# A change to a kernel

A Trainium2 kernel in raw Bass. Each change is traced through the code before it is run; then its result is given, and at the end why.

## The inputs

From the reference program:

~~~python
D_MODEL = 1024
BATCH = 1
SEQ = 1024
DEPTH = 1
DEC_BATCH = 8
DEC_SEQ = 1
PAST_LEN = 1024
PAGE_SIZE = 128
N_META = 16
BLOCK = 128
FOX_HEADS = 8
FOX_DH = 64
FOX_W = FOX_HEADS * FOX_DH
GLA_HEADS = 4
GLA_DK = 64
GLA_DV = 128
GLA_K = GLA_HEADS * GLA_DK
GLA_V = GLA_HEADS * GLA_DV
GLA_RANK = 16
GLA_TAU = 16.0
D_FF = ((-(-8 * D_MODEL // 3) + 255) // 256) * 256
LN_EPS = 1e-5
NORM_EPS = 1e-6
NEG_INF = -1e30
ALPHA = (2.0 * DEPTH) ** 0.25
BETA = (8.0 * DEPTH) ** -0.25
IN_SPLITS = (FOX_W, FOX_W, FOX_W, FOX_HEADS, GLA_K, GLA_K, GLA_V, GLA_V, GLA_RANK, D_MODEL, D_MODEL)
N_IN = sum(IN_SPLITS)
kernel_name = 'fox_gla_hybrid_step'
_drawn_inputs = setup_inputs
def setup_inputs(seed: int = 0) -> dict:
    key = jax.random.key(seed)
    ks = jax.random.split(key, 24)
    n_pages = PAST_LEN // PAGE_SIZE
    n_used = DEC_BATCH * n_pages
    n_pool = n_used + max(1, n_used // 4)
    nrm = lambda k, shape, s: jax.random.normal(k, shape, jnp.float32) * s
    page_table = jax.random.permutation(ks[5], n_pool)[:n_used].reshape(DEC_BATCH, n_pages).astype(jnp.int32)
    return {
        'x_prompt': nrm(ks[0], (BATCH, SEQ, D_MODEL), 1.0),
        'x_sample': nrm(ks[1], (DEC_BATCH, DEC_SEQ, D_MODEL), 1.0),
        'cache_k': nrm(ks[2], (DEPTH, n_pool, PAGE_SIZE, FOX_HEADS, FOX_DH), 1.0),
        'cache_v': nrm(ks[3], (DEPTH, n_pool, PAGE_SIZE, FOX_HEADS, FOX_DH), 1.0),
        'cache_lf': jax.nn.log_sigmoid(nrm(ks[4], (DEPTH, n_pool, PAGE_SIZE, FOX_HEADS), 1.0)),
        'state_gla': nrm(ks[6], (DEPTH, DEC_BATCH, GLA_HEADS, GLA_DK, GLA_DV), 1.0),
        'page_table': page_table,
        'meta': nrm(ks[7], (N_META, D_MODEL), 1.0),
        'w_in': nrm(ks[8], (DEPTH, D_MODEL, N_IN), D_MODEL ** -0.5),
        'b_f': nrm(ks[9], (DEPTH, FOX_HEADS), 0.1),
        'w_a2': nrm(ks[10], (DEPTH, GLA_RANK, GLA_K), GLA_RANK ** -0.5),
        'b_a': nrm(ks[11], (DEPTH, GLA_K), 0.1),
        'gla_norm_g': 1.0 + nrm(ks[12], (DEPTH, GLA_DV), 0.1),
        'w_pa': nrm(ks[13], (DEPTH, FOX_W, D_MODEL), FOX_W ** -0.5),
        'w_pb': nrm(ks[14], (DEPTH, GLA_V, D_MODEL), GLA_V ** -0.5),
        'w_o': nrm(ks[15], (DEPTH, D_MODEL, D_MODEL), D_MODEL ** -0.5 * BETA),
        'ln1_g': 1.0 + nrm(ks[16], (DEPTH, D_MODEL), 0.1),
        'ln1_b': nrm(ks[17], (DEPTH, D_MODEL), 0.05),
        'w_gate': nrm(ks[18], (DEPTH, D_MODEL, D_FF), D_MODEL ** -0.5),
        'w_up': nrm(ks[19], (DEPTH, D_MODEL, D_FF), D_MODEL ** -0.5),
        'w_down': nrm(ks[20], (DEPTH, D_FF, D_MODEL), D_FF ** -0.5 * BETA),
        'ln2_g': 1.0 + nrm(ks[21], (DEPTH, D_MODEL), 0.1),
        'ln2_b': nrm(ks[22], (DEPTH, D_MODEL), 0.05),
    }
def setup_inputs(seed=0):
    import zlib
    import numpy as np
    out = dict(_drawn_inputs(seed))
    spreads = {}
    factors = {'gla_norm_g': 3.72}
    for name, (base, spread) in spreads.items():
        noise = np.random.default_rng([zlib.crc32(name.encode()), seed]).standard_normal(out[name].shape)
        drawn = base * np.exp(spread * noise) if base else spread * noise
        out[name] = jnp.asarray(drawn.astype(out[name].dtype))
    for name, factor in factors.items():
        out[name] = (out[name] * factor).astype(out[name].dtype)
    return out
~~~

## The kernel

This version passes the check below. Parts that the changes do not touch are left out, as marked.

~~~python
from contextlib import ExitStack
import numpy as np
import concourse.bass as bass
from concourse import mybir
F32 = mybir.dt.float32
F32R = mybir.dt.float32r
BF16 = mybir.dt.bfloat16
I32 = mybir.dt.int32
ALU = mybir.AluOpType
ACT = mybir.ActivationFunctionType
AX = mybir.AxisListType.X
P = 128
D = 1024
KT = D // P
META, SEQ, NB = 16, 1024, 8
TP = META + SEQ
T = TP + NB
NT = 9
TAIL = TP - 8 * P
CHUNKS = [(0, 352), (352, 352), (704, 344)]
FH, DH = 8, 64
FW = FH * DH
# ... lines 23 to 48 left out
def width(t):
    return P if t < 8 else TAIL
SEG = 384
SEGS = -(-TP // SEG)
PER_SEG = SEG // P
def steps_of_a_pair():
    out = []
    for s in range(SEGS):
        q0, q1 = SEG * s, min(SEG * (s + 1), TP)
# ... lines 58 to 62 left out
TILES = steps_of_a_pair()
STEPS = len(TILES)
SEG_END = [max(x for x in range(STEPS) if TILES[x][0] == s) for s in range(SEGS)]
def pieces(i):
    nk = min(P * (i + 1), TP)
# ... lines 68 to 74 left out
ST_BANKS, MIX_BANKS, ITEM_BANKS, RING_P = [3, 4], [2, 5], [0, 1], 2
# ... lines 76 to 98 left out
class Banks:
# ... lines 100 to 103 left out
    def end(self, times):
# ... lines 105 to 120 left out
Y_TILES = [(META + P * t, P) for t in range(4)] + [(TP, NB)] + [(META + P * t, P) for t in range(4, 8)]
POOL_SHIFTS = 3
def chunk_of(token):
    return next(c for c, (c0, cw) in enumerate(CHUNKS) if token < c0 + cw)
GATE_BANKS = [[4, 5, 6], [7, 4, 5], [6, 7, 4], [5, 6, 7]]
# ... lines 126 to 132 stand in the diff
    with es:
        sems = {}
        def sem(name):
            if name not in sems:
                sems[name] = es.enter_context(nc.semaphore(name))
            return sems[name]
# ... lines 139 to 141 left out
        psum = es.enter_context(nc.psum_tensor("psum", [P, 8, 512], F32))
# ... lines 143 to 163 left out
        ones = keep("ones", [P, P])
        onesr = keep("onesr", [DH + 2, P], F32R)
# ... lines 166 to 185 left out
        xlast = at_a()("xlast", [TAIL + NB, D])
        a, b = at_a(), at_b()
        fz, fe, lfT = a("fz", [FH, T]), a("fe", [FH, T]), a("lfT", [FH, T])
        negc, lones = b("negc", [FH, TP]), b("lones", [FH, TP])
# ... lines 190 to 198 left out
        pt = c("pt", [P, RING_P, 2, SEG])
        nmT = c("nmT", [DH + 2, 2, SEG], F32R)
        nmax, nms = c("nmax", [P, 2, 3, NT]), c("nms", [P, 2, NT, 2], F32R)
        negc_tok, lf_tok = c("negc_tok", [P, NT, FH]), c("lf_tok", [P, NT, FH])
        vT = nc.alloc_sbuf_tensor_at("vT", [P, T], F32, offset=R1)
        qk_even, qk_odd = region(GATED, HALF), region(OHB, HALF)
        qk = [[put(f"{x}{e}", [P, T], F32R) for x in ("qh", "ql", "kh", "kl")]
# ... lines 206 to 212 stand in the diff
        early = a("early", [P, P], BF16)
        rec = a("rec", [P, SEG])
        cb, k_tok, of = b("cb", [P, 2, TP]), b("k_tok", [P, NT, P]), b("of", [P, 2, SEG])
        SMALL = 32 * 80
        LFS = GATED - SMALL - 2048
        a, b, c = at_a(), at_b(), region(C_AFTER, LFS - C_AFTER)
        kv = [a("kv0", [P, NPAGE, FW]), b("kv1", [P, NPAGE, FW])]
        later_rows = c("later_rows", [P, P])
        ss = c("ss", [P, NB, NPAGE, FH])
        lfs = nc.alloc_sbuf_tensor_at("lfs", [P, NB, NPAGE, FH], F32, offset=LFS)
# ... lines 223 to 256 left out
        negc_dram = nc.dram_tensor("negc_scratch", [FH, TP], F32, kind="Internal").ap()
        alr_dram = nc.dram_tensor("alr_scratch", [RANK, T], F32, kind="Internal").ap()
        def bank(b):
            return psum[:, b, :]
# ... lines 261 to 282 left out
        def _(sp):
# ... lines 284 to 299 left out
            for t in range(NT):
                rows = P if t < 8 else TAIL + NB
# ... lines 302 to 308 left out
                else:
                    sp.dma_start(xlast[0:TAIL, :], IN["x_prompt"][0, SEQ - TAIL:SEQ, :])\
                        .then_inc(sem("x_loaded8"), 16)
                    sp.dma_start(xlast[TAIL:TAIL + NB, :], IN["x_sample"][:, 0, :])\
# ... lines 313 to 329 left out
            def spread(j, h):
                sp.dma_start(cb[:, h:h + 1, :], negc_dram[2 * j + h:2 * j + h + 1, :].partition_broadcast(P))\
# ... lines 332 to 350 left out
            def store_pair(j):
# ... lines 352 to 354 left out
                o = OUT["k_prompt"][0, 0].rearrange("t h d -> t (h d)")
                sp.dma_start(o[0:8 * P, P * j:P * j + P].rearrange("(t p) c -> p t c", p=P),
                             k_tok[:, 0:8, :]).then_inc(sem("kv_stored"), 16)
                sp.dma_start(o[8 * P:TP, P * j:P * j + P], k_tok[0:TAIL, 8, :])\
# ... lines 359 to 370 stand in the diff
                        panel_free(PAN_QKV + 3 * j + 3 + m)
                        columns((PAN_QKV + 3 * j + 3 + m) % RING, w_in, FW * m + P * j + P)
                    else:
# ... lines 374 to 385 left out
            sp.wait_ge(sem("kv_stored"), KV_STORES * 16 * 4)
# ... lines 387 to 444 left out
        def _(pool):
# ... lines 446 to 448 left out
            pool.memset(ones[:, :], 1.0).then_inc(made, 1)
# ... lines 450 to 454 left out
            pool.affine_select(out=tri[:, :], in_=ones[:, :], compare_op=ALU.is_ge, fill=0.0, base=0,
                               pattern=[[1, P]], channel_multiplier=-1).then_inc(made, 1)
            pool.wait_ge(made, 4)
            pool.affine_select(out=low[:, :], in_=ones[:, :], compare_op=ALU.is_gt, fill=0.0, base=0,
# ... lines 459 to 472 left out
            pool.tensor_copy(onesr[0:2, :], ones[0:2, :]).then_inc(made, 1)
            pool.tensor_copy(onesr[DH:DH + 2, :], ones[DH:DH + 2, :]).then_inc(made, 1)
# ... lines 475 to 492 left out
            for i, (t0, w) in enumerate(Y_TILES[:NT - 1]):
                pool.wait_ge(sem("y_centred"), i + 1)
                pool.tensor_tensor(ytok[0:w, i, :], ytok[0:w, i, :], gbc[0:w, 0, :], ALU.mult)\
# ... lines 496 to 501 left out
        def _(pe):
# ... lines 503 to 513 left out
            def job(p, slot, banks, ks, xs, release=True, before_chunk=None, half=None, after=None):
                if p is not None:
                    pe.wait_ge(sem("panel_split"), p + 1)
                for c, (c0, cw) in enumerate(CHUNKS):
# ... lines 518 to 522 left out
                    for n, k in enumerate(ks):
                        w = (wt(wh, slot, k), wt(wl, slot, k))
                        x = [h[:, xs[1][n], c0:c0 + cw] for h in xs[0]]
                        first = mm(out, w[0], x[0], start=(n == 0), stop=False)
                        if release and c == 0 and n == 0:
                            first.then_inc(sem("panel_used"), 1)
# ... lines 529 to 574 left out
            def turn(parts, banks, extra):
                for g, b in enumerate(banks):
                    take(b)
                    for t in range(4 * g, min(4 * g + 4, NT)):
                        w = width(t)
                        last = turned(psum[0:w, b, (t - 4 * g) * P:(t - 4 * g + 1) * P], parts,
                                      slice(t * P, t * P + w))
                    if g == 2:
                        for m, e in enumerate(extra):
                            last = turned(psum[0:NB, b, (m + 1) * P:(m + 2) * P], e, slice(TP, T))
# ... lines 585 to 602 left out
            def prepare(p):
                qh, ql, kh, kl = qk[p % 2]
                for u, (kind, g) in enumerate(UNITS):
# ... lines 606 to 616 left out
                    for t in range(4 * g, min(4 * g + 4, NT)):
                        w = width(t)
                        last = turned(psum[0:w, b, (t - 4 * g) * P:(t - 4 * g + 1) * P], parts,
                                      slice(t * P, t * P + w))
# ... lines 621 to 624 left out
                    if g == 2:
                        last = turned(psum[0:NB, b, P:2 * P], parts, slice(TP, T))
                        if kind == "kt":
                            yield
                            last = turned(psum[0:NB, b, 2 * P:3 * P], (qh, ql), slice(TP, T))
# ... lines 630 to 637 left out
            def scores(p, i, n, rows_before):
# ... lines 639 to 648 left out
                for h, b in enumerate(ITEM_BANKS):
                    rows = slice(DH * h, DH * h + DH)
# ... lines 651 to 657 left out
            def rows_of(p, s, pieces_before):
                items_free(pieces_before, SEGS * p + s)
                pe.wait_ge(sem("max_split"), SEGS * p + s + 1)
# ... lines 661 to 676 left out
            def tile_scores(g):
                j, x = divmod(g, STEPS)
                s, t, c0, n, first, _ = TILES[x]
                qh, ql, kh, kl = qk[j % 2]
                w, off, par = width(t), c0 % SEG, (SEGS * j + s) % 2
                if g > 0:
                    pe.wait_ge(sem("probs_ready"), 2 * g)
                if first:
                    pe.wait_ge(sem("rows_ready"), 2 * (SEGS * j + s + 1))
                keys, queries = slice(P * t, P * t + w), slice(c0, c0 + n)
                diagonal = c0 == P * t
                for a, b_, start in ((kh, qh, True), (kh, ql, False), (kl, qh, False)):
                    for h, b in enumerate(ST_BANKS):
                        rows = slice(DH * h, DH * h + DH)
                        mm(psum[0:w, b, 0:n], a[rows, keys], b_[rows, queries], start=start, stop=False)
                for h, b in enumerate(ST_BANKS):
                    rows = slice(DH * h, DH * h + 2)
                    last = mm(psum[0:w, b, 0:n], onesr[rows, 0:w], nmT[rows, par, off:off + n], start=False,
# ... lines 695 to 701 left out
            def mix(g):
                j, x = divmod(g, STEPS)
                s, t, c0, n, first, end = TILES[x]
                w, off = width(t), c0 % SEG
                if x == 0:
                    n6, n7 = unit_uses(j, len(UNITS))
                    pe.wait_ge(bank_free[6], n6)
                    pe.wait_ge(bank_free[7], n7)
# ... lines 710 to 718 stand in the diff
            filler = prepare(0)
            for g in range(-STEPS, 4 * STEPS + 1):
                j, x = divmod(g, STEPS)
# ... lines 722 to 730 left out
                maxima_at(j, x, 1)
                for _ in range(HALF_SLICE):
                    next(filler, None)
# ... lines 734 to 740 stand in the diff
                last = mm(bank(b), ident[0:NB, n:n + 1].to_broadcast([NB, P]), sq_tok[:, :], start=True,
                          stop=True)
                give(b, last)
# ... lines 744 to 749 left out
            last = mm(psum[:, 2, 0:64], ones[0:NB, :], dself[:, :, :].rearrange("a b h -> a (b h)"),
# ... lines 751 to 757 left out
            mm(bank(3), ones[:, :], flat(lfs), start=True, stop=False)
            mm(bank(3), later_rows[:, :], flat(lfp), start=False, stop=False)
            last = mm(psum[:, 3, :].rearrange("q (b p h) -> q b p h", b=NB, p=NPAGE), ones[0:NB, :],
# ... lines 761 to 771 left out
            last = mm(psum[:, 5, 0:64], ones[0:64, :], dmx[:, :], start=True, stop=True)
# ... lines 773 to 775 left out
            last = mm(bank(6), ones[:, :], flat(ss), start=True, stop=True)
# ... lines 777 to 786 left out
            def sample_outputs(n):
                settled(n % 2)
                for m in range(4):
                    last = mm(psum[:, 7, m * NB + n:m * NB + n + 1], own_v[n % 2][:, m * P:(m + 1) * P],
                              ones[0:FH, 0:1], start=True, stop=True)
# ... lines 792 to 797 left out
            for i in range(2):
# ... lines 799 to 833 left out
                def within(c):
                    n, b = width(c), 2 * (c % 2)
                    cols = slice(c * P, c * P + n)
# ... lines 837 to 839 left out
                    for h in range(2):
                        rows = slice(64 * h, 64 * h + 64)
                        last = mm(psum[0:n, b + h, 0:n], ke[rows, cols], qe[rows, cols],
# ... lines 843 to 869 left out
                for h in range(2):
                    rows = slice(64 * h, 64 * h + 64)
# ... lines 872 to 913 left out
            with pe.Fori(0, FGROUPS - 1) as g:
# ... lines 915 to 923 left out
                for c, (c0, cw) in enumerate(CHUNKS):
                    pe.wait_ge(sem("hidden_split"), 6 * g + 4 + c)
                    for m in range(KT):
# ... lines 927 to 929 left out
                        for k in range(2):
# ... lines 931 to 933 left out
                            first = mm(out, w[0], x[0], start=(k == 0), stop=False)
                            if (c, m, k) in ((0, 0, 0), (2, 4, 0)):
                                first.then_inc(sem("panel_used"), 1)
# ... lines 937 to 939 left out
                B.end(FGROUPS - 1)
# ... lines 941 to 962 left out
            for i, (t0, w) in enumerate(Y_TILES):
# ... lines 964 to 966 left out
                for m in range(2):
                    slot, out = (4 + m) % RING, psum[0:w, 2 * (i % 4) + m, :]
                    for k in range(2):
                        high, low_ = hh[:, k, t0:t0 + w], hl[:, k, t0:t0 + w]
                        part = slice(k * 512, (k + 1) * 512)
                        mm(out, high, wh[:, slot, part], start=(k == 0), stop=False)
                        mm(out, low_, wh[:, slot, part], start=False, stop=False)
                        last = mm(out, high, wl[:, slot, part], start=False, stop=(k == 1))
                last.then_inc(sem("y_made"), 1)
        @block.scalar
        def _(act):
# ... lines 978 to 981 left out
            def read(b, ins):
                ins.then_inc(bank_free[b], 1)
                B.use(b)
# ... lines 985 to 989 left out
            for n in range(2 * NT):
                t, g, b = n // 2, n % 2, XT_BANKS[n]
                rows = P if t < 8 else TAIL + NB
                filled(b)
                src = bank(b).rearrange("p (k c) -> p k c", k=4)[:, :, 0:rows]
                do(xh[:, 4 * g:4 * g + 4, t * P:t * P + rows], src, ACT.Copy).then_inc(sem("xh_ready"), 1)
# ... lines 996 to 998 left out
            for c, (c0, cw) in enumerate(CHUNKS):
# ... lines 1000 to 1002 left out
                do(alr_early[:, c0:c0 + cw], psum[ROW_ALR:ROW_ALR + RANK, c, 0:cw], ACT.Copy)\
# ... lines 1004 to 1020 left out
            act.dma_start(lf_out[8 * P:TP, :], lf_tok[0:TAIL, 8, :]).then_inc(sem("lf_stored"), 16)
            act.dma_start(OUT["lf_sample"][0, :, 0, :], slf[:, :]).then_inc(sem("lf_stored"), 16)
            def unit(p, u):
# ... lines 1024 to 1027 left out
                if kind in "qk":
                    filled(b)
                    do((qh if kind == "q" else kh)[:, c0:c0 + cw], psum[:, b, 0:cw], ACT.Copy,
                       scale=DH ** -0.5 if kind == "q" else 1.0).then_inc(sem("qk_high"), 1)
                    B.use(b)
                elif kind == "v":
                    filled(b)
                    if g == 2:
                        do(svT[:, p, :], psum[:, b, TP - c0:T - c0], ACT.Copy).then_inc(sem("svT_ready"), 1)
                        act.wait_ge(sem("svT_ready"), p + 1)
                    read(b, do(vT[:, c0:c0 + cw], psum[:, b, 0:cw], ACT.Copy))
                elif kind == "kt":
                    B.use(b)
                else:
                    v = vx[p % 2]
                    if g == 0 and p >= 2:
# ... lines 1044 to 1057 stand in the diff
                c0, cw = CHUNKS[c]
                filled(b)
                read(b, do(gated[:, m, c0:c0 + cw], psum[:, b, 0:cw], ACT.Copy))
            def row_copy(p, s):
                act.wait_ge(sem("rows_full"), SEGS * p + s + 1)
                n, par = min(SEG, TP - SEG * s), (SEGS * p + s) % 2
                for h, b in enumerate(ITEM_BANKS):
                    do(nmT[DH * h:DH * h + 2, par, 0:n], psum[0:2, b, 0:n], ACT.Copy)\
# ... lines 1066 to 1070 left out
            def probabilities(g):
# ... lines 1072 to 1075 left out
                if g >= RING_P:
                    act.wait_ge(sem("mixed_in"), g - RING_P + 1)
                for h, b in enumerate(ST_BANKS):
                    do(pt[0:w, g % RING_P, h, 0:n], psum[0:w, b, 0:n], ACT.Exp,
                       bias=negc_tok[0:w, t, 2 * j + h:2 * j + h + 1]).then_inc(sem("probs_ready"), 1)
            def mix_copy(j, s):
# ... lines 1082 to 1088 stand in the diff
            for g in range(-STEPS, 4 * STEPS + 1):
                j, x = divmod(g, STEPS)
                if 0 <= g < 4 * STEPS:
                    probabilities(g)
# ... lines 1093 to 1099 left out
                    for u in range(len(UNITS)):
                        if UNIT_DONE[u] == x:
                            unit(j + 1, u)
                elif j == 3:
# ... lines 1104 to 1110 stand in the diff
            act.dma_start(OUT["v_sample"][0, :, 0, :, :].rearrange("b h d -> b (h d)"), skv[32:32 + NB, :])\
                .then_inc(sem("skv_stored"), 16)
            act.dma_start(OUT["k_sample"][0, :, 0, :, :].rearrange("b h d -> b (h d)"), skv[0:NB, :])\
                .then_inc(sem("skv_stored"), 16)
            act.wait_ge(sem("o_done"), 1)
            act.wait_ge(sem("kv_stored"), KV_STORES * 16 * 4)
# ... lines 1117 to 1124 left out
            for c, (c0, cw) in enumerate(CHUNKS):
                b = GATE_BANKS[3][c]
                filled(b)
                read(b, do(gated[:, 3, c0:c0 + cw], psum[:, b, 0:cw], SILU))
# ... lines 1129 to 1140 left out
            for i in range(2):
# ... lines 1142 to 1153 left out
                do(eg[:, :], gx[:, TP:T], ACT.Exp, scale=1.0 / TAU).then_inc(sem("eg_ready"), 1)
                act.wait_ge(sem("gd_ready"), 2 * i + 2)
                do(gy[:, 0:TP], gx[:, 0:TP], ACT.Exp, scale=-1.0 / TAU).then_inc(sem("decays"), 1)
                act.wait_ge(sem("decays"), 3 * i + 1)
                do(gx[:, 0:TP], gx[:, 0:TP], ACT.Exp, scale=1.0 / TAU).then_inc(sem("decays"), 1)
# ... lines 1159 to 1161 left out
                for c, (c0, cw) in enumerate(CHUNKS):
                    filled(A3[c])
                    read(A3[c], do(gvT[:, c0:c0 + cw], psum[:, A3[c], 0:cw], ACT.Copy))
                for g, b in enumerate(G_KTURN):
                    filled(b)
                    if g < 2:
                        ins = do(ke_tok[:, 4 * g:4 * g + 4, :], bank(b).rearrange("p (t c) -> p t c", t=4),
                                 ACT.Copy)
                    else:
                        ins = do(ke_tok[0:TAIL, 8, :], psum[0:TAIL, b, 0:P], ACT.Copy)
                    read(b, ins)
                def values_turned(v):
                    for g, b in enumerate(G_VTURN[v]):
                        filled(b)
                        cols = slice(v * P, (v + 1) * P)
                        if g < 2:
                            ins = do(vb_tok[:, 4 * g:4 * g + 4, cols],
                                     bank(b).rearrange("p (t c) -> p t c", t=4), ACT.Copy)
                        else:
                            do(vs_tok[:, cols], psum[0:NB, b, P:2 * P], ACT.Copy).then_inc(sem("vs_ready"), 1)
                            ins = do(vb_tok[0:TAIL, 8, cols], psum[0:TAIL, b, 0:P], ACT.Copy)
                        read(b, ins)
# ... lines 1184 to 1186 left out
                for c, (c0, cw) in enumerate(CHUNKS):
                    b, full = v1[c]
                    act.wait_ge(bank_full[b], full)
                    do(gvT[:, c0:c0 + cw], psum[:, b, 0:cw], ACT.Copy).then_inc(bank_free[b], 1)
                values_turned(1)
                for c in range(NT + 1):
                    if c < NT:
                        skip([2 * (c % 2), 6 + c % 2])
                    if c > 0:
# ... lines 1196 to 1199 left out
                        do(go[:, :, q * P:q * P + n], src, ACT.Copy).then_inc(sem("go_ready"), 1)
                        read(b, do(gsq[:, :, q * P:q * P + n], src, ACT.Square))
# ... lines 1202 to 1204 left out
                do(go[:, :, TP:T], src, ACT.Copy).then_inc(sem("go_ready"), 1)
                read(G_OS, do(gsq[:, :, TP:T], src, ACT.Square))
                act.wait_ge(sem("state_ready"), NT * i + NT)
                for hh_ in range(2):
                    rows = slice(64 * hh_, 64 * hh_ + 64)
# ... lines 1210 to 1212 left out
                for hh_ in range(2):
                    rows = slice(64 * hh_, 64 * hh_ + 64)
# ... lines 1215 to 1217 left out
                for h in range(2):
                    for c, (c0, cw) in enumerate(CHUNKS):
                        b = (A3, B3)[h][c]
                        filled(b)
                        read(b, do(gsq[:, h, c0:c0 + cw], psum[:, b, 0:cw], ACT.Ln, scale=1.0 / GDV,
# ... lines 1223 to 1230 left out
            for h in range(GH):
                do(oh[:, 4 + h, :], gated[:, h, :], ACT.Copy).then_inc(sem("og_high"), 1)
            with act.Fori(0, KT) as m:
                B.loop(m, [2, 2, 2, 2, 2, 2, 0, 0])
                for c, (c0, cw) in enumerate(CHUNKS):
# ... lines 1236 to 1238 left out
                    read(A3[c], do(mixed[:, bass.ds(m, 1), c0:c0 + cw], psum[:, A3[c]:A3[c] + 1, 0:cw],
# ... lines 1240 to 1252 left out
            def norm(tag, eps_col, gain, shift, high):
# ... lines 1254 to 1262 left out
                def root(c):
# ... lines 1264 to 1268 left out
                    read(b, ins)
                def affine(c):
# ... lines 1271 to 1276 left out
                    if high:
                        for q in range(2):
                            act.wait_ge(sem(f"{tag}_aff"), KT * c + 4 * q + 4)
                            do(xh[:, 4 * q:4 * q + 4, c0:c0 + cw], mixed[:, 4 * q:4 * q + 4, c0:c0 + cw],
                               ACT.Copy).then_inc(sem("x1_high"), 1)
# ... lines 1282 to 1292 left out
            for k in range(KT):
                do(mixed[:, k, :], mixed[:, k, :], ACT.Copy, scale=ALPHA).then_inc(sem("y_scaled"), 1)
            def gate_act(u, c):
                c0, cw = CHUNKS[c]
                filled(A3[c])
                read(A3[c], do(sg[:, u, c0:c0 + cw], psum[:, A3[c], 0:cw], SILU))
            def hidden_high(g, u, c):
# ... lines 1300 to 1302 left out
                do(hh[:, u, c0:c0 + cw], hf[:, n % 2, 0:cw], ACT.Copy).then_inc(sem("hidden_high"), 1)
            with act.Fori(0, FGROUPS - 1) as g:
# ... lines 1305 to 1313 left out
                B.end(FGROUPS - 1)
            def y_copy(i):
                w = Y_TILES[i][1]
                act.wait_ge(sem("y_turned"), i + 1)
                do(ytok[0:w, i, :].rearrange("p (a c) -> p a c", a=2), psum[0:w, 6:8, :], ACT.Copy)\
# ... lines 1319 to 1348 left out
        def _(dve):
# ... lines 1350 to 1353 left out
            def read(b, ins):
                ins.then_inc(bank_free[b], 1)
                B.use(b)
# ... lines 1357 to 1362 left out
            def link(ins):
                chain[0] += 1
                ins.then_inc(sem("dve_steps"), 1)
                dve.wait_ge(sem("dve_steps"), chain[0])
            for n in range(2 * NT):
                t, g, b = n // 2, n % 2, XT_BANKS[n]
                rows = P if t < 8 else TAIL + NB
                dve.wait_ge(sem("xh_ready"), n + 1)
                src = bank(b).rearrange("p (k c) -> p k c", k=4)[:, :, 0:rows]
                cols = slice(t * P, t * P + rows)
                read(b, ve.tensor_tensor(xl[:, 4 * g:4 * g + 4, cols], src, f(xh[:, 4 * g:4 * g + 4, cols]),
                                         ALU.subtract))
            skip(A3)
            link(ve.memset(lones[:, :], 1.0))
            for b in range(8):
                settled(b)
            link(ve.memset(nmax[:, :, 1:3, :], 3e38))
            link(ve.memset(nmax[:, :, 0, :], 0.0))
            dve.wait_ge(sem("fz_ready"), 3)
            link(ve.tensor_scalar(lfT[:, :], fz[:, :], 0.0, None, ALU.min))
# ... lines 1383 to 1385 left out
            ve.tensor_tensor_scan(negc[:, :], lones[:, :], lfT[:, 0:TP], 0.0, ALU.mult, ALU.subtract)\
                .then_inc(sem("negc_ready"), 1)
            filled(3)
            ve.tensor_copy(slf[:, :], psum[0:NB, 3, NT * FH:(NT + 1) * FH]).then_inc(sem("slf_ready"), 1)
# ... lines 1390 to 1397 stand in the diff
            settled(4)
            dve.sem_inc(sem("negc_turned"), 1)
            def unit(p, u):
# ... lines 1401 to 1404 left out
                if kind in "qk":
# ... lines 1406 to 1408 left out
                    read(b, ve.scalar_tensor_tensor(
                        out=lower[:, c0:c0 + cw], in0=psum[:, b, 0:cw], scalar=DH ** -0.5 if kind == "q" else 1.0,
                        in1=f(high[:, c0:c0 + cw]), op0=ALU.mult, op1=ALU.subtract))
                elif kind == "kt":
                    if g == 0:
                        if p > 0:
                            dve.wait_ge(sem("kv_stored"), KV_STORES * 16 * p)
# ... lines 1416 to 1418 left out
                    if g < 2:
                        ins = ve.tensor_copy(k_tok[:, 4 * g:4 * g + 4, :],
                                             bank(b).rearrange("p (t c) -> p t c", t=4))
                    else:
# ... lines 1423 to 1427 left out
                        ins = ve.tensor_copy(k_tok[0:TAIL, 8, :], psum[0:TAIL, b, 0:P])
                    read(b, ins)
                else:
                    B.use(b)
            def maxima(p, i, n):
# ... lines 1433 to 1437 left out
                for h, b in enumerate(ITEM_BANKS):
                    s = psum[0:nq, b, 0:c1 - c0]
                    ve.tensor_tensor_reduce(out=s, in0=s, in1=cb[0:nq, h, c0:c1], scale=-1.0, scalar=3e38,
                                            op0=ALU.add, op1=ALU.min, accum_out=nmax[0:nq, h, n, i:i + 1])\
                        .then_inc(sem("scores_read"), 1)
            def max_split(p, s):
                i0 = PER_SEG * s
                blocks = slice(i0, i0 + PER_SEG)
# ... lines 1446 to 1448 left out
                for n in range(1, s + 1):
                    link(ve.tensor_tensor(whole, whole, nmax[:, :, n, blocks], ALU.min))
                if p > 0:
                    dve.wait_ge(sem("rows_full"), SEGS * (p - 1) + s + 1)
                ve.tensor_copy(nms[:, :, blocks, 0], whole).then_inc(sem("max_high"), 1)
                dve.wait_ge(sem("max_high"), SEGS * p + s + 1)
# ... lines 1455 to 1459 left out
                        maxima(p, i, n)
                        if i % PER_SEG == PER_SEG - 1 and n == len(pieces(i)) - 1:
                            max_split(p, i // PER_SEG)
# ... lines 1463 to 1476 stand in the diff
                if g >= 2:
                    j2, x2 = divmod(g - 2, STEPS)
                    if x2 in SEG_END:
# ... lines 1480 to 1483 left out
                        if UNIT_DONE[u] == x:
                            unit(j + 1, u)
                elif j == 3:
# ... lines 1487 to 1493 stand in the diff
                ve.tensor_tensor(ol[:, r, 0:TP], o32[:, r, 0:TP], f(oh[:, r, 0:TP]), ALU.subtract)\
                    .then_inc(sem("ol_ready"), 1)
            dve.wait_ge(sem("stok"), 8)
            link(ve.tensor_tensor(sqk[:, :], sq_tok[:, :], skv[0:NB, :], ALU.mult))
            link(ve.tensor_reduce(sself[:, :], sqk[:, :].rearrange("b (h d) -> b h d", d=DH), AX, ALU.add))
            def diagonal(src, n):
                ve.tensor_tensor(dself[:, :, :], src[:, :].unsqueeze(1).to_broadcast([NB, NB, FH]),
                                 ident[0:NB, 0:NB].unsqueeze(2).to_broadcast([NB, NB, FH]), ALU.mult)\
# ... lines 1502 to 1505 left out
            link(ve.memset(lfs[:, :, :, :], 0.0))
            for p in reversed(range(NPAGE - 1)):
                link(ve.tensor_tensor(lfs[:, :, p, :], lfs[:, :, p + 1, :], lfp[:, :, p + 1, :], ALU.add))
            ve.sem_inc(sem("lfs_ready"), 1)
            filled(2)
            read(2, ve.tensor_copy(sbc[:, :, :], psum[:, 2, 0:64].rearrange("q (b h) -> q b h", b=NB)))
            settled(2)
            diagonal(slf, 2)
            for n in range(NB):
# ... lines 1515 to 1518 left out
                read(b, ve.tensor_tensor(k, k, bank(b).unsqueeze(1).to_broadcast([P, NPAGE, FW]), ALU.mult))
                settled(b)
                ve.tensor_reduce(ss[:, n, :, :], k.rearrange("q p (h d) -> q p h d", d=DH), AX, ALU.add)\
# ... lines 1522 to 1526 left out
            read(3, ve.tensor_tensor(whole, whole, bank(3), ALU.add))
            settled(3)
            link(ve.tensor_reduce(mx[:, :, :], ss[:, :, :, :].rearrange("q b p h -> q b h p"), AX, ALU.max))
            ve.tensor_tensor(mx[:, :, :], mx[:, :, :], sbc[:, :, :], ALU.max).then_inc(sem("mx_ready"), 1)
            filled(4)
            read(4, ve.tensor_reduce(mcol[:, :], psum[0:64, 4, 0:P], AX, ALU.max))
            settled(4)
            ve.tensor_scalar(dmx[:, :], ident[0:64, 0:64], mcol[:, 0:1], None, ALU.mult)\
                .then_inc(sem("dmx_ready"), 1)
            filled(5)
            read(5, ve.tensor_copy(mbc[:, :, :], psum[:, 5, 0:64].rearrange("q (b h) -> q b h", b=NB)))
# ... lines 1538 to 1543 left out
            read(6, ve.tensor_reduce(den[:, :, :], bank(6).rearrange("q (b p h) -> q b h p", b=NB, p=NPAGE),
# ... lines 1545 to 1547 left out
            link(ve.tensor_tensor(den[:, :, :], den[:, :, :], spr[:, :, :], ALU.add))
            link(ve.reciprocal(den[:, :, :], den[:, :, :]))
            for n in range(NB):
# ... lines 1551 to 1554 left out
                read(b, ve.tensor_tensor(own_v[b][:, :].rearrange("h (g d) -> h g d", d=DH),
                                         psum[0:FH, b, :].rearrange("h (g d) -> h g d", d=DH),
                                         ident[0:FH, 0:FH].unsqueeze(2).to_broadcast([FH, FH, DH]), ALU.mult))
            dve.wait_ge(sem("svT_ready"), 4)
            filled(7)
            for hh_ in range(2):
                rows = slice(64 * hh_, 64 * hh_ + 64)
# ... lines 1562 to 1565 left out
                link(ve.tensor_tensor(o, own, svT[rows, :, :], ALU.mult))
                if hh_ == 0:
                    link(ve.tensor_tensor(o, po, o, ALU.add))
                else:
                    read(7, ve.tensor_tensor(o, po, o, ALU.add))
                    settled(7)
                link(ve.tensor_tensor(o, o, dd, ALU.mult))
            link(ve.tensor_copy(oh[:, 0:4, TP:T], onum[:, :, :]))
            ve.tensor_tensor(ol[:, 0:4, TP:T], onum[:, :, :], f(oh[:, 0:4, TP:T]), ALU.subtract)\
# ... lines 1575 to 1582 left out
            link(ve.memset(stp[:, :, :, :], 0.0))
            for i in range(2):
# ... lines 1585 to 1587 left out
                for c, b in enumerate(G_LG):
# ... lines 1589 to 1591 left out
                    read(b, ve.tensor_scalar(gx[:, c0:c0 + cw], psum[:, b, 0:cw], bai[:, 0:1], 0.0,
# ... lines 1593 to 1598 left out
                for c in range(NT):
                    cols = slice(c * P, c * P + width(c))
                    step(ve.tensor_tensor_scan(gy[:, cols], ones[:, 0:width(c)], gx[:, cols], 0.0,
                                               ALU.mult, ALU.add))
                full = gy[:, 0:8 * P].rearrange("p (c t) -> p c t", t=P)
                step(ve.tensor_copy(gl[:, 0, 0:8], full[:, :, P - 1]))
                step(ve.tensor_copy(gl[:, 0, 8:9], gy[:, TP - 1:TP]))
                step(ve.tensor_copy(gl[:, 2, 0:8], full[:, :, P // 2 - 1]))
                step(ve.tensor_copy(gl[:, 2, 8:9], gy[:, 8 * P + TAIL // 2 - 1:8 * P + TAIL // 2]))
# ... lines 1608 to 1611 left out
                ve.tensor_scalar(gx[:, 8 * P:TP], gy[:, 8 * P:TP], gl[:, 2, 8:9], None, ALU.subtract)\
                    .then_inc(sem("gd_ready"), 1)
                ve.tensor_tensor(gl[:, 1, :], gl[:, 0, :], gl[:, 2, :], ALU.subtract).then_inc(sem("gl_ready"), 1)
                step(ve.memset(gx[:, TP:T], 1.0))
                step(ve.memset(gy[:, TP:T], 1.0))
                dve.wait_ge(sem("decays"), 3 * i + 3)
                for c, (c0, cw) in enumerate(CHUNKS):
                    filled(A3[c])
                    read(A3[c], ve.scalar_tensor_tensor(out=qe[:, c0:c0 + cw], in0=psum[:, A3[c], 0:cw],
                                                        scalar=GDK ** -0.5, in1=gx[:, c0:c0 + cw],
                                                        op0=ALU.mult, op1=ALU.mult))
                for c, (c0, cw) in enumerate(CHUNKS):
                    filled(B3[c])
                    read(B3[c], ve.tensor_tensor(ke[:, c0:c0 + cw], psum[:, B3[c], 0:cw], gy[:, c0:c0 + cw],
# ... lines 1626 to 1628 left out
                ve.tensor_tensor(sst[:, :, :], sst[:, :, :], eg[:, :].unsqueeze(2).to_broadcast([P, NB, P]),
                                 ALU.mult).then_inc(sem("sst_faded"), 1)
                dve.wait_ge(sem("sst_faded"), i + 1)
                for m in range(4):
                    b = G_VB[m]
                    filled(b)
                    for q in range(2):
                        n = 2 * m + q
                        for h in range(2):
                            rows = slice(64 * h, 64 * h + 64)
                            ins = ve.scalar_tensor_tensor(
# ... lines 1640 to 1650 left out
                for c in range(NT):
# ... lines 1652 to 1671 left out
                    else:
                        ins = ve.scalar_tensor_tensor(out=stt[:, :], in0=stt[:, :], scalar=gl[:, 0, c:c + 1],
# ... lines 1674 to 1692 left out
                for h in range(2):
# ... lines 1694 to 1696 left out
                    ve.scalar_tensor_tensor(out=g1, in0=go[:, h:h + 1, :], scalar=gng[:, 0:1], in1=g1,
                                            op0=ALU.mult, op1=ALU.mult).then_inc(sem("gated_ready"), 1)
# ... lines 1699 to 1732 left out
            for m in range(KT):
                for c, (c0, cw) in enumerate(CHUNKS):
                    b = (A3, B3)[m % 2][c]
                    cols = slice(c0, c0 + cw)
# ... lines 1737 to 1741 left out
                    ve.scalar_tensor_tensor(out=y, in0=f(xl[:, m, cols]), scalar=ALPHA, in1=y,
                                            op0=ALU.mult, op1=ALU.add).then_inc(sem("residual"), 1)
# ... lines 1744 to 1747 left out
                    else:
                        dve.wait_ge(sem("ysum_part"), n - 3)
                        ins = ve.tensor_tensor(ysum[:, cols], ysum[:, cols], y, ALU.add)
                    ins.then_inc(sem("ln1_sum") if m == KT - 1 else sem("ysum_part"), 1)
            def norm(tag, low_too, tile_sums=None):
# ... lines 1753 to 1771 left out
                def normalise(c):
# ... lines 1773 to 1775 left out
                    ve.reciprocal(r, r).then_inc(sem(f"{tag}_root"), 1)
# ... lines 1777 to 1851 left out
            def scales(i):
                w = Y_TILES[i][1]
                dve.wait_ge(sem("y_deviation"), i + 1)
                ve.reciprocal(ysd[0:w, i:i + 1], ysd[0:w, i:i + 1]).then_inc(sem("y_root"), 1)
# ... lines 1856 to 1859 left out
            def shift(i):
                w = Y_TILES[i][1]
                y = ytok[0:w, i, :]
                if i == NT - 1:
                    dve.wait_ge(sem("y_centred"), NT)
                    ve.tensor_tensor(y, y, gbc[0:w, 0, :], ALU.mult).then_inc(sem("y_gained_last"), 1)
# ... lines 1866 to 1882 left out
def kernel(**inputs):
# ... lines 1884 to 1888 left out
    for name in inputs:
        a = _np.ascontiguousarray(inputs[name])
        arrays[f"in_{name}"] = a
        ins[name] = nc.dram_tensor(f"in_{name}", a.shape, mybir.dt.from_np(a.dtype), kind="ExternalInput").ap()
# ... lines 1893 to 1897 left out
~~~

## The check

Each version is built for the chip and then run in the instruction-level simulator with its race detector on. The run must end, and the outputs must be finite and agree with the reference within bounds. A version can fail by a data race, a semaphore race, a deadlock, NaN or inf, wrong values, a read of memory that it has not written, or a refusal by the build. The simulator fills memory that was never written with NaN and refuses most reads of bytes that still belong to an earlier tile.

## Change 1, to the kernel above

~~~diff
--- before.py
+++ after.py
@@ -126,7 +126,7 @@
 GLA_COLUMNS = [O_RB + P * m for m in range(GH)] \
     + [c for i in range(2) for c in (O_QB + P * i, O_KB + P * i, O_VB + 2 * P * i, O_VB + 2 * P * i + P)]
 SILU = ACT.Silu
-KV_STORES = 6
+KV_STORES = 4
 LF_PARTS = [NB * NPAGE * x // 3 for x in range(4)]
 def build(nc, IN, OUT):
     es = ExitStack()
@@ -206,7 +206,7 @@
               for e, put in enumerate((qk_even, qk_odd))]
         o32 = nc.alloc_sbuf_tensor_at("o32", [P, 4, T], F32, offset=OLB)
         a, b = at_a(), at_b()
-        vx = [a(f"vx{e}", [P, NT, 3 * DH]) for e in range(2)]
+        vx = [a(f"vx{e}", [P, NT, P]) for e in range(2)]
         low = a("low", [P, P])
         identb = a("identb", [P, P], BF16)
         later = a("later", [P, P], BF16)
@@ -359,12 +359,9 @@
                     .then_inc(sem("kv_stored"), 16)
                 o = OUT["v_prompt"][0, 0].rearrange("t h d -> t (h d)")
                 v = vx[j % 2]
-                for h in range(2):
-                    cols = slice(P * j + DH * h, P * j + DH * h + DH)
-                    sp.dma_start(o[0:8 * P, cols].rearrange("(t p) c -> p t c", p=P),
-                                 v[:, 0:8, 2 * DH * h:2 * DH * h + DH]).then_inc(sem("kv_stored"), 16)
-                    sp.dma_start(o[8 * P:TP, cols],
-                                 v[0:TAIL, 8, 2 * DH * h:2 * DH * h + DH]).then_inc(sem("kv_stored"), 16)
+                sp.dma_start(o[0:8 * P, P * j:P * j + P].rearrange("(t p) c -> p t c", p=P), v[:, 0:8, :])\
+                    .then_inc(sem("kv_stored"), 16)
+                sp.dma_start(o[8 * P:TP, P * j:P * j + P], v[0:TAIL, 8, :]).then_inc(sem("kv_stored"), 16)
             for j in range(4):
                 for m in range(3):
                     if j < 3:
@@ -710,9 +707,12 @@
                 if first and SEGS * j + s > 0:
                     pe.wait_ge(sem("o_copied"), 2 * (SEGS * j + s))
                 pe.wait_ge(sem("probs_ready"), 2 * (g + 1))
-                for h, b in enumerate(MIX_BANKS):
-                    last = mm(psum[:, b, off:off + n], vx[j % 2][0:w, t, DH * h:DH * h + P],
-                              pt[0:w, g % RING_P, h, 0:n], start=first, stop=end)
+                for part, b in enumerate(MIX_BANKS):
+                    for h in range(2):
+                        cols = slice(DH * h, DH * h + DH)
+                        left = vx[j % 2][0:w, t, cols] if part == 0 else ones[0:w, cols]
+                        last = mm(psum[cols, b, off:off + n], left, pt[0:w, g % RING_P, h, 0:n], start=first,
+                                  stop=end)
                 last.then_inc(sem("mixed_in"), 1)
             for b in range(6):
                 settled(b)
@@ -734,7 +734,7 @@
             pe.wait_ge(sem("scores_read"), 2 * len(PIECES) * 4)
             pe.wait_ge(sem("rows_ready"), 2 * SEGS * 4)
             pe.wait_ge(sem("probs_ready"), 2 * STEPS * 4)
-            pe.wait_ge(sem("o_read"), 2 * SEGS * 4)
+            pe.wait_ge(sem("o_read"), SEGS * 4)
             def spread_query(n):
                 b = n % 2
                 take(b)
@@ -1044,14 +1044,12 @@
                         act.wait_ge(sem("kv_stored"), KV_STORES * 16 * (p - 1))
                     filled(b)
                     if g < 2:
-                        read(b, do(v[:, 4 * g:4 * g + 4, :].rearrange("p t (b c) -> p t b c", c=DH)[:, :, 0:3:2, :],
-                                   bank(b).rearrange("p (t h c) -> p t h c", t=4, h=2), ACT.Copy))
+                        read(b, do(v[:, 4 * g:4 * g + 4, :], bank(b).rearrange("p (t c) -> p t c", t=4), ACT.Copy))
                     else:
                         do(skv[32:32 + NB, P * p:P * p + P], psum[0:NB, b, P:2 * P], ACT.Copy)\
                             .then_inc(sem("sv_ready"), 1)
                         act.wait_ge(sem("sv_ready"), p + 1)
-                        read(b, do(v[0:TAIL, 8, :].rearrange("p (b c) -> p b c", c=DH)[:, 0:3:2, :],
-                                   psum[0:TAIL, b, 0:P].rearrange("p (h c) -> p h c", h=2), ACT.Copy))
+                        read(b, do(v[0:TAIL, 8, :], psum[0:TAIL, b, 0:P], ACT.Copy))
             def gate_unit(i):
                 m, c = GATE_UNITS[i]
                 b = unit_bank(4 * len(UNITS) + i)
@@ -1082,7 +1080,7 @@
                 n = min(SEG, TP - SEG * s)
                 act.wait_ge(sem("mixed_in"), STEPS * j + SEG_END[s] + 1)
                 if SEGS * j + s > 0:
-                    act.wait_ge(sem("o_read"), 2 * (SEGS * j + s))
+                    act.wait_ge(sem("o_read"), SEGS * j + s)
                 for h, b in enumerate(MIX_BANKS):
                     do(of[:, h, 0:n], psum[:, b, 0:n], ACT.Copy).then_inc(sem("o_copied"), 1)
             act.wait_ge(sem("negc_turned"), 1)
@@ -1104,7 +1102,7 @@
                     for i in range(len(GATE_UNITS)):
                         if GATE_DONE[i] == x:
                             gate_unit(i)
-            act.wait_ge(sem("o_read"), 2 * SEGS * 4)
+            act.wait_ge(sem("o_read"), SEGS * 4)
             for r in range(4):
                 do(oh[:, r, 0:TP], o32[:, r, 0:TP], ACT.Copy).then_inc(sem("oh_ready"), 1)
             act.wait_ge(sem("sv_ready"), 4)
@@ -1390,8 +1388,6 @@
             link(ve.tensor_copy(lf_tok[0:TAIL, 8, :], psum[0:TAIL, 3, 8 * FH:9 * FH]))
             read(3, ve.tensor_copy(lf_tok[:, 0:8, :], psum[:, 3, 0:8 * FH].rearrange("p (t h) -> p t h", h=FH)))
             filled(4)
-            for e in range(2):
-                link(ve.memset(vx[e][:, :, DH:2 * DH], 1.0))
             link(ve.memset(negc_tok[:, 8, :], 0.0))
             link(ve.tensor_copy(negc_tok[0:TAIL, 8, :], psum[0:TAIL, 4, 8 * FH:9 * FH]))
             read(4, ve.tensor_copy(negc_tok[:, 0:8, :], psum[:, 4, 0:8 * FH].rearrange("p (t h) -> p t h", h=FH)))
@@ -1463,14 +1459,10 @@
             def outputs(j, s):
                 n = min(SEG, TP - SEG * s)
                 dve.wait_ge(sem("o_copied"), 2 * (SEGS * j + s + 1))
-                for h in range(2):
-                    rows, sums = slice(DH * h, DH * h + DH), slice(DH - DH * h, 2 * DH - DH * h)
-                    ve.reciprocal(rec[rows, 0:n], of[sums, h, 0:n]).then_inc(sem("recip"), 1)
-                for h in range(2):
-                    rows = slice(DH * h, DH * h + DH)
-                    dve.wait_ge(sem("recip"), 2 * (SEGS * j + s) + h + 1)
-                    ve.tensor_tensor(o32[rows, j, SEG * s:SEG * s + n], of[rows, h, 0:n], rec[rows, 0:n],
-                                     ALU.mult).then_inc(sem("o_read"), 1)
+                ve.reciprocal(rec[:, 0:n], of[:, 1, 0:n]).then_inc(sem("recip"), 1)
+                dve.wait_ge(sem("recip"), SEGS * j + s + 1)
+                ve.tensor_tensor(o32[:, j, SEG * s:SEG * s + n], of[:, 0, 0:n], rec[:, 0:n], ALU.mult)\
+                    .then_inc(sem("o_read"), 1)
             for g in range(-STEPS, 4 * STEPS + 2):
                 j, x = divmod(g, STEPS)
                 maxima_at(j, x, 0)
@@ -1487,7 +1479,7 @@
                     for i in range(len(GATE_UNITS)):
                         if GATE_DONE[i] == x:
                             B.use(unit_bank(4 * len(UNITS) + i))
-            dve.wait_ge(sem("o_read"), 2 * SEGS * 4)
+            dve.wait_ge(sem("o_read"), SEGS * 4)
             ve.tensor_copy(later_rows[:, :], low[:, :]).then_inc(sem("o_done"), 1)
             for r in range(4):
                 dve.wait_ge(sem("oh_ready"), r + 1)
~~~

### Trace

1. The hunks, in order:
   - `KV_STORES` goes from 6 to 4.
   - `vx` goes from `[P, NT, 3 * DH]` to `[P, NT, P]`, first in the `at_a()` region, ahead of `low`, `identb`, `later`, `early`, `rec`.
   - `store_pair`: two v DMAs replace four.
   - `mix`: four half-column matmuls into banks 2 and 5, with `ones` as stationary operand for bank 5.
   - PE's final `o_read` wait is halved.
   - ACT copies V without the gap.
   - `mix_copy` and the ACT tail use halved `o_read` counts.
   - DVE loses the memset of the `vx` ones.
   - `outputs`: one reciprocal and one multiply over 128 partitions.
   - DVE's final `o_read` wait is halved.

2. `KV_STORES` and the stores. Per pair, K makes two DMAs and V now makes two, so four increments of 16. Pair 0 ends at 64 and pair 3 at 256, and the waits `KV_STORES * 16 * 4` ask for 256. DVE's wait at p = 1 asks for 64 and ACT's at p = 2 asks for 64, each the full total of the earlier pairs. Sources `v[:, 0:8, :]` and `v[0:TAIL, 8, :]` match destinations of 8 by 128 and 16 by 128. The count closes.

3. V copies. For g < 2, `bank(b).rearrange("p (t c) -> p t c", t=4)` is `[128, 4, 128]`, and so is the destination. For g = 2 both sides are `[16, 128]`. All 128 columns that the stores and `mix` read are written, on the rows they use. No unwritten byte is read here.

4. `mix`. For part 0, h = 0, columns 0:64 of `vx` go to PSUM partitions 0:64; for h = 1, columns 64:128 go to partitions 64:128. Part 1 puts the sum of `pt` for each head on the same partitions of bank 5. Does the second `start=first` erase the first half's bits? The Trainium skill's PSUM page limits the clear to the bank and the 32-partition quadrants written, so halves 0:64 and 64:128 are disjoint. Both halves use one row span, so no row-tile collision arises. `ones` is a kept F32 buffer written by the pool. The operands are legal.

5. `outputs`. `of[:, 1, :]` holds sums on all partitions and `of[:, 0, :]` holds numerators, so full-width reciprocal and product agree with the new layout. `recip` rises once per segment and is awaited at `SEGS * j + s + 1`: 1 first, 12 last with SEGS = 3. `o_read` rises once per segment: 12 at the end, as the three final waits ask. At segment 1 ACT waits for `o_read` 1 before refilling `of`, and DVE waits for `o_copied` 4 before touching `rec`, so the last read of `rec` is finished by then. Counts and ordering close.

6. Removed memset. Nobody now reads a ones column in `vx`. `link` counts its own chain, so two fewer links shift nothing. ACT still waits on `negc_turned` before the main loop. No wait is lost.

7. The smaller `vx` moves its followers. Old offsets within A: `vx0` 0 to 6912, `vx1` 6912 to 13824 (9 * 192 * 4 = 6912), `low` from 13824. New: `vx0` 0 to 4608, `vx1` 4608 to 9216, `low` 9216 to 9728, `identb` 9728 to 9984, `later` 9984 to 10240, `early` 10240 to 10496, `rec` 10496 to 12032.
   Do these bytes have an earlier owner? `a, b = at_a(), at_b()` before `fz, fe, lfT = a(...)` opens the same region; each is `[FH, T]` F32, 1048 * 4 = 4192 bytes. So `fz` is 0 to 4192, `fe` 4192 to 8384, `lfT` 8384 to 12576, on partitions 0 to 7. The old `low` began 1248 bytes past the end of `lfT`. The new `low`, `identb`, `later` and `early` lie wholly inside `lfT` on those partitions.
   The definition of `at_a` is left out. That a call restarts at the region's base is supported by `xlast`, `fz`, `vx` and `kv0` each taking a new call, and by `later_rows` rescuing `low` before `kv0` may use A.

8. Which write comes last? The pool makes `low` near its start: `ones`, a few `made` steps, `tri`, `wait_ge(made, 4)`, then `low`. DVE writes `lfT` after all x tiles have been turned and `fz_ready` has reached 3: `link(ve.tensor_scalar(lfT[:, :], fz[:, :], 0.0, None, ALU.min))`. The write covers all T columns, so rows 0 to 7 of the constants are replaced by log-forget values. Nothing printed rebuilds `low`.
   Are the constants needed afterwards? `ve.tensor_copy(later_rows[:, :], low[:, :])` runs after attention and feeds `mm(bank(3), later_rows[:, :], flat(lfp), ...)`. That alone gives wrong decode decay sums: eight rows of the triangle hold log sigmoids instead of 0 and 1.

9. The BF16 constants. The lines that build and read `identb`, `later` and `early` are left out; their names and the `diagonal` flag point to the causal mask added to scores. If clobbered, each holds 8 rows of 64 F32 words read as 128 BF16 values. The low halves are essentially arbitrary mantissa bits, and about one in 256 has an all-ones exponent; among 512 low halves per matrix about two inf or NaN are expected. In a matmul one such value times zero is NaN. A large finite value could also turn a mask term strongly positive, and `ACT.Exp` then gives inf. Either reaches `pt` and the prompt output.

10. Is the overlap also a race? Pool's early writes and DVE's `lfT` write are separated by PE and ACT work, whose waits for Pool are left out. DVE's read of `low` follows its own `lfT` write through `link`. An unordered pair is possible but not shown.

11. Weighing. The arithmetic rewrite, counts and PSUM groups hold; the fault is the address shift, which overlays the pool's constants with `lfT`. Corrupted `low` gives finite errors in the decode path, but the corrupted BF16 masks act earlier and probably produce NaN or inf in attention. The forecast is non-finite values, with wrong values next and a race behind them; the residual doubt is the hidden region helper.

Verdict before the run: it produces NaN or inf (chance of passing: 14 in 100).

### Result

The version read memory that it had not written, or went out of bounds.

~~~text
RuntimeError: Attempt to read data for sbuf tensor identb_101 (id: 58) accessed memory that's potentially conflicting with
  - lfT_72 (line 154, 
~~~

## Trying a fix

Step 7 found this fault: the smaller `vx` puts `identb` (`identb_101`, id 58) at 9728 to 9984, inside `lfT` (`lfT_72`, 8384 to 12576). Line 154 stands in the `lfT` entry, where the message is cut. Padding of 4608 bytes restores `low` to 13824 and moves its followers too.

~~~diff
--- before.py
+++ after.py
@@ -208,4 +208,5 @@
         a, b = at_a(), at_b()
         vx = [a(f"vx{e}", [P, NT, P]) for e in range(2)]
+        spacer = a("spacer", [P, NT, P])
         low = a("low", [P, P])
         identb = a("identb", [P, P], BF16)
~~~

The spacer is 9 * 128 * 4 = 4608 bytes, so `low`, `identb`, `later`, `early` and `rec` return to their offsets of the passing version, past `lfT`, and the region again ends at 16640. Nothing reads or writes the spacer. `vx` still lies over `fz`, `fe` and `lfT`, but ACT's wait on `negc_turned` precedes its V copies. The main doubt is a second fault in the half-column `mix` matmuls, whose helper is left out; the traced counts support a pass. Chance of passing: 85 in 100.

The patched version passed the check.

The patched version passed the whole check; it was not run on a chip. The run confirms the forecast, including that the `mix` matmuls hid no second fault. The patch cures the fault: the constants no longer share bytes with `lfT`. It gives up the 4608 bytes that the smaller `vx` freed. By the traced offsets, 12576 - 9216 = 3360 bytes of padding would already clear `lfT`; that padding was not run.

## Why change 1 failed

The deciding rule comes from the check: most reads of bytes that another tensor holds are refused, whatever their value. Before the change, the ones columns kept `vx` large enough that the constants began past `lfT`; nothing else printed kept them apart. A chip would very likely be harmed (not run): `identb` and `lfT` share bytes on eight partitions, and `low`, overlaid likewise, is still read by `ve.tensor_copy(later_rows[:, :], low[:, :])`.

The trace in hindsight. The cause was reached, but not the reported outcome: non-finite values were forecast, while the simulator refused the read of `identb` first. Steps 7 and 8 decided it; the offsets recount correctly, and so do the semaphore totals 64 and 256.

False is step 11, "The forecast is non-finite values": the true result is the refused read, because the check tracks whose bytes are read before any value matters. Also false is a phrase of step 2, "each the full total of the earlier pairs": ACT's 64 at p = 2 is the total of pair 0 alone, where pairs 0 and 1 make 128. Pair 0 is the earlier user of `vx[0]`, and pair 1's stores are issued only after DVE's own wait for 64, so the wait still suffices.

Step 7 inferred what `at_a` does from its printed calls, since its definition is left out; the message and the pass with the spacer support the inference. Step 9's mask and NaN estimate rested on left-out readers and remains not run. Step 10's race was not reported, though by the message `lfT` had already been written over `identb`. The damage to `low` is a second effect of the same overlap; the patched version lacks it, since `low` is back at 13824.

To carry over. When a buffer changes size in a region allocated by running offset, recompute the offsets of everything after it and compare them, and the times of use, with the other groups opened on the same base, especially for constants written early and read late.
